# State-space and memory-attention mixer with a 32-expert top-4 feed-forward layer

A Trainium2 kernel in Tile, and a series of changes to it. Each change is traced through the code, then its result is given.

The kernel mixes a state-space branch with attention over a memory, applies a first layer norm, and routes 256 tokens to 32 experts, four per token. The expert loop is unrolled: each pass loads twelve weight tiles from the 22-slot pool `big`, gathers up to 64 tokens by a one-hot matmul, runs the up and down projections in PSUM banks, and every second pass adds a pair of experts into `acc`. Experts with more than 64 tokens are finished by a runtime `tc.If` holding a `tc.For_i` with three further rounds per expert. The last pair is accumulated in PSUM on top of `acc`, and `finish` applies the second layer norm and stores `out`; it is done again after an overflow. `pin` keeps the tensor, scalar and vector engines in program order where it is used, and Tile's dependency tracking and slot releases order the rest.

## The inputs

The reference program's inputs, by name, type and shape:

~~~text
x: float32 [1, 256, 1024]
mem: float32 [1, 256, 1024]
positions: int32 [1, 256]
mem_w_k: float32 [1024, 256]
mem_w_v: float32 [1024, 256]
l0_w_in: float32 [1024, 1024]
l0_s5_a_re: float32 [48, 64]
l0_s5_a_im: float32 [48, 64]
l0_s5_log_dt: float32 [48]
l0_s5_b_re: float32 [48, 64, 16]
l0_s5_b_im: float32 [48, 64, 16]
l0_s5_c_re: float32 [48, 16, 64]
l0_s5_c_im: float32 [48, 16, 64]
l0_s5_d: float32 [768]
l0_s5_w_glu: float32 [768, 768]
l0_s5_b_glu: float32 [768]
l1_w_in: float32 [1024, 2568]
l1_ml_conv_q: float32 [4, 384]
l1_ml_conv_k: float32 [4, 384]
l1_ml_b_i: float32 [4]
l1_ml_b_f: float32 [4]
l1_ml_norm_g: float32 [768]
l2_w_in: float32 [1024, 2560]
l2_ret_norm_g: float32 [768]
l3_w_in: float32 [1024, 1024]
l3_s5_a_re: float32 [48, 64]
l3_s5_a_im: float32 [48, 64]
l3_s5_log_dt: float32 [48]
l3_s5_b_re: float32 [48, 64, 16]
l3_s5_b_im: float32 [48, 64, 16]
l3_s5_c_re: float32 [48, 16, 64]
l3_s5_c_im: float32 [48, 16, 64]
l3_s5_d: float32 [768]
l3_s5_w_glu: float32 [768, 768]
l3_s5_b_glu: float32 [768]
w_out: float32 [1, 1024, 1024]
ln1_g: float32 [1, 1024]
ln1_b: float32 [1, 1024]
ln2_g: float32 [1, 1024]
ln2_b: float32 [1, 1024]
router_w: float32 [1, 1024, 32]
router_b: float32 [1, 32]
exp_w_gu: float32 [1, 32, 1024, 2048]
exp_b_gu: float32 [1, 32, 2048]
exp_w_down: float32 [1, 32, 1024, 1024]
exp_b_down: float32 [1, 32, 1024]
~~~

## The kernel

This version passes the check below. Parts that the changes do not touch are left out, as marked.

~~~python
import math
from contextlib import ExitStack
import concourse.bass as bass
import concourse.tile as tile
from concourse import mybir
from concourse.masks import make_identity
from concourse._compat import with_exitstack
F32 = mybir.dt.float32
I32 = mybir.dt.int32
U32 = mybir.dt.uint32
AF = mybir.ActivationFunctionType
ALU = mybir.AluOpType
AX = mybir.AxisListType
P = 128
D = 1024
NT = 256
KT = D // P
MIX = 768
NG, NS, NH = 48, 64, 16
Q, NC = 8, 32
NE = 32
CAP = 64
ALPHA = 2.0 ** 0.25
LN_EPS = 1e-5
MISS = 8192.0
NBIG = 22
# ... lines 27 to 32 left out
RND = 12582912.0
# ... lines 34 to 65 left out
):
    nc = tc.nc
    V, S, PE, G, SP = nc.vector, nc.scalar, nc.tensor, nc.gpsimd, nc.sync
    keep = ctx.enter_context(tc.tile_pool(name="keep", bufs=1))
    big = ctx.enter_context(tc.tile_pool(name="big", bufs=NBIG))
    psum = ctx.enter_context(tc.tile_pool(name="psum", bufs=8, space=bass.MemoryType.PSUM))
    dram = ctx.enter_context(tc.tile_pool(name="dram", bufs=1, space=bass.MemoryType.DRAM))
    pre = ExitStack()
    prep = pre.enter_context(tc.tile_pool(name="pre", bufs=1))
    def big_tile(name):
        return big.tile([P, 2048], F32, tag="big", name=name)
    def bank(name):
        return psum.tile([P, 512], F32, tag="ps", name=name)
    def small(name, shape=(P, NG), dt=F32):
        return prep.tile(list(shape), dt, tag=name, name=name)
    def keep_t(name, shape, dt=F32):
        return keep.tile(list(shape), dt, tag=name, name=name)
    last_of = {}
    def pin(ins):
        key = (ins.ins.engine, id(nc.cur_bb.bb))
        if key in last_of:
            tc.add_manual_dep(
                ins.ins, last_of[key],
                mybir.DependencyInfo(mybir.DependencyClass.NoSync, mybir.DependencyReason.DATA), reason="order",
            )
        last_of[key] = ins.ins.name
        return ins
    class Ordered:
        def __init__(self, eng):
            self.eng = eng
        def __getattr__(self, name):
            f = getattr(self.eng, name)
            return f if name == "dma_start" else lambda *a, **k: pin(f(*a, **k))
    S = Ordered(S)
    V = Ordered(V)
    def mm(o, lhsT, rhs, start, stop, shared=False):
        pin(PE.matmul(o, lhsT, rhs, start=start, stop=stop, skip_group_check=shared))
    def tr(o, in_, idn=None):
        pin(PE.transpose(o, in_, ident if idn is None else idn))
    def tt(o, x0, x1, op, eng=None):
        return (eng or V).tensor_tensor(out=o, in0=x0, in1=x1, op=op)
    def ts(o, x0, s1, op0, s2=None, op1=ALU.bypass, eng=None):
        return (eng or V).tensor_scalar(out=o, in0=x0, scalar1=s1, scalar2=s2, op0=op0, op1=op1)
    def stt(o, x0, s, x1, op0, op1):
        return V.scalar_tensor_tensor(out=o, in0=x0, scalar=s, in1=x1, op0=op0, op1=op1)
    ones = keep_t("ones", (P, P))
# ... lines 112 to 114 left out
    def busy(n):
        ps = bank("busy") if n else None
        for _ in range(n):
            mm(ps[:, 0:P], ones, ones, True, True)
# ... lines 119 to 184 left out
    dbg("@xT", None)
    def transposed(name, src):
        t = big_tile(name).rearrange("p (k n) -> p k n", k=KT)
        for i in range(2):
            for k4 in range(2):
                ps = bank(f"{name}{i}{k4}")
                for k in range(4):
                    kt = 4 * k4 + k
                    tr(ps[:, P * k : P * k + P], src[:, i, kt * P : (kt + 1) * P])
                S.copy(t[:, 4 * k4 : 4 * k4 + 4, i * P : (i + 1) * P], ps.rearrange("p (k n) -> p k n", k=4))
        return t
# ... lines 196 to 214 left out
    def together(*chains):
        chains = list(chains)
        while chains:
            chains = [c for c in chains if next(c, chains) is not chains]
    dt, mag, tmp = small("dt"), small("mag"), small("tmp")
    den, num, co_re, co_im = small("den"), small("num"), small("co_re"), small("co_im")
    def denominator():
        yield tt(den, lam_re, lam_re, ALU.mult)
        yield tt(tmp, lam_im, lam_im, ALU.mult)
        yield tt(den, den, tmp, ALU.add)
        yield V.reciprocal(den, den)
    together(dve_exp(dt, par[:, 2, :], "ea"), denominator())
    ang, kf, r1, r2, sgn = small("ang"), small("kf"), small("r1"), small("r2"), small("sgn")
    sn, cs, kh, dl = small("sn"), small("cs"), small("kh"), small("dl")
    def series(o, coef, last):
        yield ts(o, r2, coef[-1], ALU.mult)
        for ck in coef[-2:0:-1]:
            yield stt(o, o, ck, r2, ALU.add, ALU.mult)
        yield stt(o, o, coef[0], last, ALU.add, ALU.mult)
# ... lines 234 to 252 left out
    def sign():
        for _ in range(3):
            yield
        yield ts(kh, kf, 0.5, ALU.mult, RND, ALU.add)
        yield ts(kh, kh, RND, ALU.subtract, -2.0, ALU.mult)
        yield tt(kh, kh, kf, ALU.add)
        yield tt(kh, kh, kh, ALU.mult)
        yield ts(sgn, kh, -2.0, ALU.mult, 1.0, ALU.add)
    def magnitude():
        yield tt(dl, dt, lam_re, ALU.mult)
        yield from dve_exp(mag, dl, "eb")
    together(angle(), sign(), magnitude())
    def cmul(o_re, o_im, x_re, x_im, y_re, y_im, t1, t2):
        tt(t1, x_re, y_re, ALU.mult)
        tt(t2, x_im, y_im, ALU.mult)
        tt(o_re, t1, t2, ALU.subtract)
        tt(t1, x_re, y_im, ALU.mult)
        tt(t2, x_im, y_re, ALU.mult)
        tt(o_im, t1, t2, ALU.add)
# ... lines 272 to 312 left out
    def power(name, j, k0, m):
        gs = slice(16 * j, 16 * j + 16)
        o = big_tile(name)
        for dst, mat, tb in ((o, m[0], tab[0]), (ptmp[j % 2], m[1], tab[1])):
            tt(
                dst.rearrange("p (g k h) -> p g k h", g=16, k=Q),
                mat[:, gs, :].unsqueeze(2).to_broadcast([P, 16, Q, NH]),
                tb[:, gs, k0 : k0 + Q].unsqueeze(3).to_broadcast([P, 16, Q, NH]), ALU.mult,
            )
        tt(o, o, ptmp[j % 2], ALU.add, G)
        return [o[:, P * g : P * g + P] for g in range(16)]
# ... lines 324 to 343 left out
    ud = dram.tile([MIX, NT], F32, tag="ud", name="ud")
# ... lines 345 to 354 left out
    def proj(name, o, lhs_of, rhs_of):
        ps = bank(name)
        for q in range(2):
            for kt in range(KT):
                mm(ps[:, NT * q : NT * q + NT], lhs_of(q, kt), rhs_of(q, kt), kt == 0, kt == KT - 1)
        S.copy(o, ps.rearrange("p (q n) -> p q n", q=2))
# ... lines 361 to 388 left out
    def cmul4(o_re, o_im, x_re, x_im, y_re, y_im, t):
        yield tt(t[0], x_re, y_re, ALU.mult)
        yield tt(t[1], x_im, y_im, ALU.mult)
        yield tt(t[2], x_re, y_im, ALU.mult)
        yield tt(t[3], x_im, y_re, ALU.mult)
        yield tt(o_re, t[0], t[1], ALU.subtract)
        yield tt(o_im, t[2], t[3], ALU.add)
    def sq(o, i_):
        return cmul4(o[:, 0], o[:, 1], i_[:, 0], i_[:, 1], i_[:, 0], i_[:, 1], s4)
# ... lines 398 to 441 left out
    kd = dram.tile([48, row], F32, tag="kd", name="kd")
# ... lines 443 to 461 left out
    SP.dma_start(wr, router_w[0].rearrange("(k p) n -> p k n", p=P))
    bgu = keep_t("bgu", (2 * NE, D))
    for b in range(2):
        SP.dma_start(bgu[NE * b : NE * b + NE, :], b_gu[0, :, D * b : D * b + D])
    dbg("@SM", None)
    scores = []
    for i in range(2):
        sc = [bank(f"sc{i}{e}") for e in range(2)]
        for h2 in range(2):
            for e in range(2):
                pe = slice(64 * e, 64 * e + 64)
                mm(
                    sc[e][:, NT * h2 : NT * h2 + NT], xqT[pe, h2, i * P : (i + 1) * P], kT[pe, h2, :],
                    True, True, True,
                )
        scores.append(sc)
    dbg("@SIN", None)
    s_in = big_tile("s_in")[:, 0:1536].rearrange("p (l n) -> p l n", l=6)
    for r2 in range(3):
        ps = bank(f"sip{r2}")
        for rr in range(2):
            for a in range(2):
                for j in range(4):
                    gl = 2 * (2 * r2 + rr) + a
                    mm(
                        ps[32 * j : 32 * j + 32, 256 * rr : 256 * rr + 256]
                        .rearrange("p (q a s) -> p a q s", q=2, a=2)[:, a],
                        u_sb[:, 12 * j + gl, :], m1t[12 * j + gl].rearrange("p (q s) -> p q s", q=2),
                        rr == 0 and a == 0, True, True,
                    )
        S.copy(s_in[:, 2 * r2 : 2 * r2 + 2, :], ps.rearrange("p (l n) -> p l n", l=2))
    svt = big_tile("sv")
    sv = [svt[:, 768 * q : 768 * q + 768] for q in range(2)]
    for q in range(2):
        dst = sv[q].rearrange("p (j l c) -> p l j c", j=4, l=6)
        for l0, l1 in ((0, 4), (4, 6)):
            ps = bank(f"stp{q}{l0}")
            for n in range(l1 - l0):
                tr(ps[:, P * n : P * n + P], s_in[:, l0 + n, P * q : P * q + P])
            S.copy(dst[:, l0:l1], ps[:, 0 : P * (l1 - l0)].rearrange("p (l j c) -> p l j c", j=4, c=NC))
    dbg("@M2A", None)
    m2 = sum((power(f"m2{j}", j, 1, (ca, cb)) for j in range(3)), [])
    dbg("@SMb", None)
    prob = big_tile("prob").rearrange("p (i h m) -> p i h m", i=2, h=4)
    for i, sc in enumerate(scores):
        mx, sm = small(f"mx{i}", (P, 4)), small(f"sm{i}", (P, 4))
        for e in range(2):
# ... lines 509 to 513 left out
        for hd in range(4):
            S.activation(
                prob[:, i, hd, :], sc[hd % 2][:, NT * (hd // 2) : NT * (hd // 2) + NT], AF.Exp,
                bias=mx[:, hd : hd + 1], scale=0.125, accum_out=sm[:, hd : hd + 1],
            )
        V.reciprocal(sm, sm)
# ... lines 520 to 527 left out
    r8f = r8.rearrange("p r c -> p (r c)")
    for o, x0, x1, op in ((g_re, s_re, s_im, ALU.add), (g_im, s_im, s_re, ALU.subtract)):
        tt(ta, x0, w_re, ALU.mult)
        tt(tb, x1, w_im, ALU.mult)
# ... lines 532 to 536 left out
    def load_wo(k2):
        t = big_tile(f"wo{k2}").rearrange("p (k n) -> p k n", k=2)
        if k2 == 3:
            SP.dma_start(t, w_out[0, MIX:D, :].rearrange("(k p) n -> p k n", p=P))
        elif k2 < 2:
            SP.dma_start(t, ov[0:P, 2 * k2 : 2 * k2 + 2, :])
        else:
            op = ov[P:192].rearrange("r (q e) n -> e r q n", e=2)
            for e in range(2):
                SP.dma_start(t[64 * e : 64 * e + 64], op[e])
        return [t[:, 0, :], t[:, 1, :]]
# ... lines 548 to 552 left out
    def most(t):
        return t.rearrange("p (r c) -> p r c", c=NC)[:, :, 0 : NC - 1]
    for q, y0, y1, op in ((0, w_re, w_im, ALU.subtract), (1, w_im, w_re, ALU.add)):
        tt(most(ta), most(g_re), most(y0), ALU.mult)
        tt(most(tb), most(g_im), most(y1), ALU.mult)
        for a in range(2):
            pa = slice(64 * a, 64 * a + 64)
            tt(xv[64 * q : 64 * q + 64, a, :, 1:NC], most(ta)[pa], most(tb)[pa], op)
    dbg("@VM", None)
    proj("vmp", vm, lambda q, kt: memT[:, kt, P * q : P * q + P], lambda q, kt: wv[:, kt, :])
    dbg("@LGL", None)
    wgl = []
    gv = w_glu.rearrange("(j r) n -> r j n", r=192)
    for k2 in range(3):
        t = big_tile(f"wgl{k2}")[:, 0:1536].rearrange("p (k n) -> p k n", k=2)
        if k2 < 2:
            SP.dma_start(t, gv[0:P, 2 * k2 : 2 * k2 + 2, :])
        else:
            gp = gv[P:192].rearrange("r (q e) n -> e r q n", e=2)
            for e in range(2):
# ... lines 573 to 577 left out
    for i in range(2):
        for m in range(2):
            ps = bank(f"pTp{i}{m}")
            for hd in range(4):
                tr(ps[:, P * hd : P * hd + P], prob[:, i, hd, m * P : (m + 1) * P])
            S.copy(pT[:, m, :, i * P : (i + 1) * P], ps.rearrange("p (h n) -> p h n", h=4))
    pv = bank("pv")
    for h2 in range(2):
        for m in range(2):
            for e in range(2):
                hd = 2 * h2 + e
                mm(
                    pv[64 * e : 64 * e + 64, NT * h2 : NT * h2 + NT], vm[:, m, 64 * hd : 64 * hd + 64],
                    pT[:, m, hd, :], m == 0 and h2 == 0, m == 1, True,
                )
    S.copy(ymem, pv.rearrange("p (q n) -> p q n", q=2))
    for k2 in range(3):
        wo += load_wo(k2)
# ... lines 596 to 598 left out
    def out_mem(i):
        for hf in range(2):
            for q in range(2):
                mm(yp[i][hf], cat[q][:, i * P : (i + 1) * P], wo[q][:, 512 * hf : 512 * hf + 512], q == 0, False)
    out_mem(1)
    dbg("@Yt", None)
    yb = [bank(f"yb{b}") for b in range(3)]
    def y_out(gl, j):
        return yb[gl // 4][32 * j : 32 * j + 32, P * (gl % 4) : P * (gl % 4) + P]
    for gl in range(12):
        for j in range(4):
            mm(
                y_out(gl, j).rearrange("p (t h) -> p t h", h=NH), u_sb[:, 12 * j + gl, :], tj[12 * j + gl],
                gl % 4 == 0, False, True,
            )
    dbg("@Yx", None)
    for gl in range(12):
        for j in range(4):
            mm(
                y_out(gl, j), xs[:, 12 * j + gl, :], m2[12 * j + gl],
                False, True, True,
            )
    dbg("@GEL", None)
# ... lines 622 to 633 left out
    for t4 in range(2):
        ts_ = slice(4 * t4, 4 * t4 + 4)
        ps = bank(f"yTa{t4}")
        for t in range(4):
            tr(ps[:, P * t : P * t + P], yg[:, 4 * t4 + t, 0:8, :].rearrange("p g h -> p (g h)"))
        (S.copy if t4 else V.tensor_copy)(yT_v[:, ts_, 0:4, :], ps.rearrange("p (t q c) -> p t q c", t=4, q=4))
    for t4 in range(2):
        ts_ = slice(4 * t4, 4 * t4 + 4)
        ps = bank(f"yTb{t4}")
        for t in range(4):
            tr(ps[0:64, P * t : P * t + P], yg[:, 4 * t4 + t, 8:12, :].rearrange("p g h -> p (g h)"))
        for e, eng in ((0, V.tensor_copy), (1, S.copy)):
            eng(
                yT_v[64 * e : 64 * e + 64, ts_, 4:6, :],
                ps[0:64, :].rearrange("p (t q e c) -> p e t q c", t=4, q=2, e=2)[:, e],
            )
    bgp = bank("bgp")
    tr(bgp[:, 0:6], bg6, ident[0:6, 0:6])
    bglu = small("bglu", (P, 6))
    V.tensor_copy(bglu, bgp[:, 0:6])
    tr(bgp[:, 8:24], gl16, ident[0:16, 0:16])
    gcol, wg, rb2 = small("gcol", (P, 16)), keep_t("wg", (P, KT, NE)), keep_t("rb2", (1, NE))
    V.tensor_copy(gcol, bgp[:, 8:24])
    tt(wg, wr, gcol[:, 0:KT].unsqueeze(2).to_broadcast([P, KT, NE]), ALU.mult, G)
    rbp = bank("rbp")
    for kt in range(KT):
        mm(rbp[0:1, 0:NE], gcol[:, KT + kt : KT + kt + 1], wr[:, kt, :], kt == 0, False)
    mm(rbp[0:1, 0:NE], ones[0:1, 0:1], rb, False, True)
    V.tensor_copy(rb2, rbp[0:1, 0:NE])
    ymT = big_tile("ymT")[:, 0:1536].rearrange("p (q n) -> p q n", q=6)
    for mq in range(6):
        ps = bank(f"zp{mq}")
        for kq in range(6):
            if mq < 4:
                mm(ps[:, 0:NT], wgl[kq][:, 192 * mq : 192 * mq + P], yT[:, kq, :], kq == 0, kq == 5)
                continue
            for e in range(2):
                c0 = 192 * (2 * (mq - 4) + e) + P
                mm(ps[64 * e : 64 * e + 64, 0:NT], wgl[kq][:, c0 : c0 + 64], yT[:, kq, :], kq == 0, kq == 5, True)
        S.activation(sgm[:, mq % 2, :], ps[:, 0:NT], AF.Sigmoid, bias=bglu[:, mq : mq + 1], scale=1.0)
        tt(ymT[:, mq, :], yT[:, mq, :], sgm[:, mq % 2, :], ALU.mult)
    dbg("ymT", ymT)
    dbg("@OUT", None)
    x_sb = big_tile("x2").rearrange("p (i d) -> p i d", i=2)
    for i in (1, 0):
        SP.dma_start(x_sb[:, i, :], x[0, i * P : (i + 1) * P, :])
    gb = big_tile("gb").rearrange("p (r n) -> p r n", r=2)
    for r, src in enumerate((ln1_g, ln1_b)):
        SP.dma_start(gb[:, r, :], src.rearrange("o n -> (o n)").partition_broadcast(P))
    def norm_stats(half, hf, n):
        st = keep_t(f"st{n}", (P, 2, 6)) if hf == 0 else norm_of[n]
        norm_of[n] = st
        V.bn_stats(st[:, hf, :], half)
    norm_of = {}
    def norm_of_stats(n):
        mv = keep_t(f"mv{n}", (P, 2))
        ve, yv, tv_ = (keep_t(f"{k}{n}", (P, 1)) for k in ("ve", "yv", "tv"))
        sh = keep_t(f"sh{n}", (P, 1), I32)
        V.bn_aggr(mv, norm_of[n])
        ts(ve, mv[:, 1:2], LN_EPS, ALU.add)
        ts(sh, ve.bitcast(I32), 1, ALU.arith_shift_right)
        ts(yv.bitcast(I32), sh, -1.0, ALU.mult, float(0x5F3759DF), ALU.add)
        f = 1.0
        for _ in range(3):
            stt(tv_, yv, ve, yv, ALU.mult, ALU.mult)
            stt(yv, tv_, 3.0 * f * f, yv, ALU.subtract, ALU.mult)
            f = -2.0 * f**3
        ts(yv, yv, 1.0 / f, ALU.mult)
        return mv[:, 0:1], yv
    iota_i, iota_j = small("iota_i", (P, CAP), I32), small("iota_j", (P, NE), I32)
    iota64 = keep_t("iota64", (P, CAP))
    G.iota(iota_i, pattern=[[1, CAP]], base=-int(MISS), channel_multiplier=0)
    G.tensor_copy(iota64, iota_i)
    iota32 = keep_t("iota32", (P, NE))
    G.iota(iota_j, pattern=[[1, NE]], base=0, channel_multiplier=0)
    G.tensor_copy(iota32, iota_j)
    lower = keep_t("lower", (P, P))
    G.affine_select(
        out=lower, in_=ones, compare_op=ALU.is_gt, fill=0.0, base=0, pattern=[[1, P]], channel_multiplier=-1
    )
    h_sb = big_tile("h_sb").rearrange("p (i d) -> p i d", i=2)
    def affine(i, hf, eng):
        hs = slice(512 * hf, 512 * hf + 512)
        tt(h_sb[:, i, hs], x_sb[:, i, hs], gb[:, 0, hs], ALU.mult, eng)
        tt(h_sb[:, i, hs], h_sb[:, i, hs], gb[:, 1, hs], ALU.add, eng)
    cat += [ymT[:, q, :] for q in range(6)]
    for i in range(2):
        for hf in range(2):
            hs = slice(512 * hf, 512 * hf + 512)
            for q in range(2, 8):
                mm(yp[i][hf], cat[q][:, i * P : (i + 1) * P], wo[q][:, hs], False, q == 7)
            stt(x_sb[:, i, hs], x_sb[:, i, hs], ALPHA, yp[i][hf], ALU.mult, ALU.add)
            norm_stats(x_sb[:, i, hs], hf, f"{i}")
        mean, rs = norm_of_stats(f"{i}")
        for hf in range(2):
            hs = slice(512 * hf, 512 * hf + 512)
            ts(x_sb[:, i, hs], x_sb[:, i, hs], mean, ALU.subtract, rs, ALU.mult)
        affine(i, 0, G)
        if i == 0:
            affine(i, 1, G)
    bdt = big_tile("bd")
    bd = bdt[0:NE, 0:D]
    SP.dma_start(bd, b_down[0])
    dbg("@router", None)
    hT = big_tile("hT").rearrange("p (k n) -> p k n", k=KT)
    lg, m8, ix = keep_t("lg", (P, 2, NE)), keep_t("m8", (P, 2, 8)), keep_t("ix", (P, 2, 8), U32)
    ixf, ex, sm2 = keep_t("ixf", (P, 2, 4)), keep_t("ex", (P, 2, 4)), keep_t("sm2", (P, 2))
    oh4, og4 = (bdt[:, D + NT * k : D + NT * k + NT].rearrange("p (i k e) -> p i k e", i=2, e=NE) for k in (1, 2))
    msk, gate, rk = (keep_t(n, (P, 2, NE)) for n in ("msk", "gate", "rk"))
    def logits(i):
        for k4 in range(2):
            ps = bank(f"hTp{i}{k4}")
            for k in range(4):
                kt = 4 * k4 + k
                tr(ps[:, P * k : P * k + P], x_sb[:, i, kt * P : (kt + 1) * P])
            S.copy(hT[:, 4 * k4 : 4 * k4 + 4, i * P : (i + 1) * P], ps.rearrange("p (k n) -> p k n", k=4))
        ps = bank(f"lgp{i}")
        mm(ps[0:NE, 0:P], rb2, ones[0:1, :], True, False)
        for kt in range(KT):
            mm(ps[0:NE, 0:P], wg[:, kt, :], hT[:, kt, i * P : (i + 1) * P], False, kt == KT - 1)
        lgt = bdt[0:NE, D + 768 + P * i : D + 768 + P * i + P]
        S.copy(lgt, ps[0:NE, 0:P])
        return lgt
    def logits_t(i, lgt):
        ps = bank(f"lgq{i}")
        tr(ps[:, 0:NE], lgt, ident[0:NE, 0:NE])
        return ps[:, 0:NE]
    def chosen(i, lgp):
        V.tensor_copy(lg[:, i, :], lgp)
        V.max(out=m8[:, i, :], in_=lg[:, i, :])
        V.max_index(out=ix[:, i, :], in_max=m8[:, i, :], in_values=lg[:, i, :])
        V.tensor_copy(ixf[:, i, :], ix[:, i, 0:4])
        tt(
            oh4[:, i], iota32.unsqueeze(1).to_broadcast([P, 4, NE]), ixf[:, i].unsqueeze(2).to_broadcast([P, 4, NE]),
            ALU.is_equal,
        )
        V.tensor_reduce(out=msk[:, i, :], in_=oh4[:, i].rearrange("p k e -> p e k"), axis=AX.X, op=ALU.add)
    def ranks(i, ps):
        stt(rk[:, i, :], msk[:, i, :], -MISS, ps, ALU.mult, ALU.add)
    def up_bias(n, sel):
        ps = [bank(f"gu{b}_{n}") for b in range(2)]
        for hf in range(2):
            for b in range(2):
                mm(
                    ps[b][64 * hf : 64 * hf + 64, :], sel[b],
                    bgu[NE * b : NE * b + NE, 512 * hf : 512 * hf + 512], True, False, True,
                )
        return ps
    def sel_of(e):
        return [ident[NE * b : NE * b + NE, NE * b + e : NE * b + e + 1].to_broadcast([NE, CAP]) for b in range(2)]
    lg0 = logits(0)
    ps = up_bias("e0", sel_of(0))
# ... lines 786 to 789 left out
    rkp0, rkp1 = bank("rkp0"), bank("rkp1")
    mm(rkp0[:, 0:NE], lower, msk[:, 0, :], True, True)
    ranks(0, rkp0[:, 0:NE])
    busy(2)
    lg1 = logits_t(1, lg1)
    mm(rkp1[:, 0:NE], ones, msk[:, 0, :], True, False, True)
    dbg("@experts", None)
    acc = big_tile("acc").rearrange("p (i d) -> p i d", i=2)
    def acc_init():
        ps = bank("gTp")
        for i in range(2):
            tr(ps[0:NE, P * i : P * i + P], gate[:, i, :])
        gT = bdt[0:NE, D : D + 2 * P].rearrange("p (i t) -> p i t", i=2)
        S.copy(gT, ps[0:NE, 0:NT].rearrange("p (i n) -> p i n", i=2))
        for i in range(2):
            for hf in range(2):
                ps = bank(f"aip{i}{hf}")
                mm(ps, gT[:, i, :], bd[:, 512 * hf : 512 * hf + 512], True, True)
                V.scalar_tensor_tensor(
                    out=acc[:, i, 512 * hf : 512 * hf + 512], in0=h_sb[:, i, 512 * hf : 512 * hf + 512],
                    scalar=ALPHA, in1=ps, op0=ALU.mult, op1=ALU.add,
                )
    pre.close()
    work = ctx.enter_context(tc.tile_pool(name="work", bufs=2))
    def wt(shape, tag, name, dt=F32):
        n = 2 if tag in ("ogT", "y") else 1
        return work.tile(list(shape), dt, tag=tag, name=f"{tag}_{name}", bufs=n)
    def gather(n, rank, base, between=lambda: None):
        oh = wt((P, 2, CAP), "oh", n)
        ps = bank(f"xgp_{n}")
        for i in range(2):
            if i:
                between()
            ts(oh[:, i, :], base, rank[i], ALU.is_equal)
            for kt in range(KT):
                mm(
                    ps[:, CAP * kt : CAP * kt + CAP], h_sb[:, i, kt * P : (kt + 1) * P], oh[:, i, :],
                    kt == 0 and i == 0, i == 1, True,
                )
        xg = wt((P, KT, CAP), "xg", n)
        S.copy(xg, ps.rearrange("p (k c) -> p k c", k=KT))
        return xg
    def slot_gates(og, rank, gt, base):
        for i in range(2):
            ts(og[:, i, :], base, rank[i], ALU.is_equal, gt[i], ALU.mult)
    def gates_t(n, og, k):
        ps = bank(f"ogp_{n}")
        for i in range(2):
            tr(ps[0:k, P * i : P * i + P], og[:, i, 0:k])
        ogT = wt((P, 2, P), "ogT", n)
        S.copy(ogT[0:k], ps[0:k, 0:NT].rearrange("p (i t) -> p i t", i=2))
        return ogT
    def up(ps, xg, w_of):
        for kt in range(KT):
            w = w_of(kt)
            for b in range(2):
                for hf in range(2):
                    mm(
                        ps[b][64 * hf : 64 * hf + 64, :], xg[:, kt, :],
                        w[:, D * b + 512 * hf : D * b + 512 * hf + 512], False, kt == KT - 1, True,
                    )
    def act(n, ps):
        xl_, xr = wt((P, 512), "xl", n), wt((P, 512), "xr", n)
        sg = wt((P, 512), "sg", n)
        V.tensor_scalar(out=xl_, in0=ps[0], scalar1=7.0, scalar2=None, op0=ALU.min)
        S.activation(sg, xl_, AF.Sigmoid, scale=1.702)
        V.tensor_scalar(out=xr, in0=ps[1], scalar1=7.0, scalar2=-7.0, op0=ALU.min, op1=ALU.max)
        V.scalar_tensor_tensor(out=xr, in0=xr, scalar=1.0, in1=xl_, op0=ALU.add, op1=ALU.mult)
        V.tensor_tensor(out=xr, in0=xr, in1=sg, op=ALU.mult)
        return xr
    def act_t(n, a):
        ps = bank(f"atp_{n}")
        for c in range(4):
            tr(ps[:, P * c : P * c + P], a[:, P * c : P * c + P])
        at = wt((P, 512), "xl", f"t{n}")
        S.copy(at, ps)
        at = at.rearrange("p (c s) -> p c s", c=4)
        return at
    def down(n, at, w_of, y):
        ps = bank(f"dn_{n}")
        for kk in range(KT):
            w = w_of(kk)
            for dh in range(2):
                mm(
                    ps[64 * dh : 64 * dh + 64, :], at[:, kk % 4, 64 * (kk // 4) : 64 * (kk // 4) + 64],
                    w[:, 512 * dh : 512 * dh + 512], kk == 0, kk == KT - 1, True,
                )
        for dh, eng in ((0, V.tensor_copy), (1, S.copy)):
            eng(y[:, 512 * dh : 512 * dh + 512], ps[64 * dh : 64 * dh + 64, :])
    def combine(n, y, ogT, done=lambda i, dh: None):
        for i in range(2):
            for dh in range(2):
                ps = bank(f"cb{i}{dh}_{n}")
                ds_ = slice(512 * dh, 512 * dh + 512)
                mm(ps, ogT[:, i, :], y[:, ds_], True, True)
                last_of["acc"] = tt(acc[:, i, ds_], acc[:, i, ds_], ps, ALU.add).ins.name
                done(i, dh)
    def load_gu(n, src, kt):
        t = big_tile(f"gu{kt}_{n}")
        SP.dma_start(t, src[kt * P : (kt + 1) * P, :])
        return t
    def load_down(n, src, k2):
        t = big_tile(f"dn{k2}_{n}").rearrange("p (k n) -> p k n", k=2)
        SP.dma_start(t, src[2 * k2 * P : (2 * k2 + 2) * P, :].rearrange("(k p) n -> p k n", p=P))
        return [t[:, 0, :], t[:, 1, :]]
    def gather_of(e, *between):
        return gather(f"e{e}", [rk[:, i, e : e + 1] for i in range(2)], iota64, *between)
    def slot_gates_of(e):
        slot_gates(
            og[:, :, CAP * (e % 2) : CAP * (e % 2) + CAP], [rk[:, i, e : e + 1] for i in range(2)],
            [gate[:, i, e : e + 1] for i in range(2)], iota64,
        )
    def rest_of_ranks():
        chosen(1, lg1)
        mm(rkp1[:, 0:NE], lower, msk[:, 1, :], False, True, True)
        ranks(1, rkp1[:, 0:NE])
        busy(3)
    xg = gather_of(0, rest_of_ranks)
    V = nc.vector
    for i in range(2):
        tt(ex[:, i, :], m8[:, i, 0:4], m8[:, i, 0:1].to_broadcast([P, 4]), ALU.subtract)
        S.activation(ex[:, i, :], ex[:, i, :], AF.Exp, accum_out=sm2[:, i : i + 1])
    V.reciprocal(sm2, sm2)
    tt(ex, ex, sm2.unsqueeze(2).to_broadcast([P, 2, 4]), ALU.mult)
    tt(og4, oh4, ex.unsqueeze(3).to_broadcast([P, 2, 4, NE]), ALU.mult)
    for i in range(2):
        V.tensor_reduce(out=gate[:, i, :], in_=og4[:, i].rearrange("p k e -> p e k"), axis=AX.X, op=ALU.add)
    og = wt((P, 2, 2 * CAP), "og", "e0")
    slot_gates_of(0)
    cnt_f = keep_t("cnt_f", (1, 1))
    dbg("rk", rk)
    dbg("gate", gate)
    def gb2_of(n):
        rows2 = big_tile(f"rows2_{n}")[0:2, 0:D]
        for r, src in enumerate((ln2_g, ln2_b)):
            SP.dma_start(rows2[r : r + 1, :], src)
        return big_tile(f"gb2_{n}").rearrange("p (r n) -> p r n", r=2), rows2
    def spread_gb2(n, gb2, rows2):
        for r in range(2):
            for hf in range(2):
                hs = slice(512 * hf, 512 * hf + 512)
                bc = bank(f"bc{r}{hf}_{n}")
                mm(bc, ident[0:2, r : r + 1].to_broadcast([2, P]), rows2[:, hs], True, True)
                S.copy(gb2[:, r, hs], bc)
    def finish(n, src, gb2, early):
        o = big_tile(f"o_{n}").rearrange("p (i d) -> p i d", i=2)
        for i in range(2):
            for hf in range(2):
                early(i, hf)
                norm_stats(src[i][hf], hf, f"{i}")
            mean, rs = norm_of_stats(f"{i}")
            nb = keep_t(f"nb{i}", (P, 1))
            stt(nb, mean, -1.0, rs, ALU.mult, ALU.mult)
            for hf in (1, 0):
                hs = slice(512 * hf, 512 * hf + 512)
                oh = o[:, i, hs]
                if hf:
                    S.activation(oh, src[i][hf], AF.Identity, bias=nb, scale=rs)
                    tt(oh, oh, gb2[:, 0, hs], ALU.mult, G)
                    tt(oh, oh, gb2[:, 1, hs], ALU.add, V if i else G)
                else:
                    stt(oh, src[i][hf], mean, gb2[:, 0, hs], ALU.subtract, ALU.mult)
                    stt(oh, oh, rs, gb2[:, 1, hs], ALU.mult, ALU.add)
            for hf in range(2):
                hs = slice(512 * hf, 512 * hf + 512)
                (SP if hf else S).dma_start(out[0, i * P : (i + 1) * P, hs], o[:, i, hs])
    y = last = None
    for e in range(NE):
        if e == NE - 2:
            gb2, rows2 = gb2_of("e")
        gu = [load_gu(f"e{e}", w_gu[0, e], kt) for kt in range(KT)]
        dn = []
        for k2 in range(4):
            dn += load_down(f"e{e}", w_down[0, e], k2)
        if e == NE - 1:
            cnt = wt((1, 1), "cnt", "cnt", I32)
            tc.add_manual_dep(
                V.tensor_copy(cnt, cnt_f).ins, last_of["acc"],
                mybir.DependencyInfo(mybir.DependencyClass.NoSync, mybir.DependencyReason.DATA), reason="order",
            )
            fullest = nc.values_load(cnt, min_val=0, max_val=NT)
        up(ps, xg, lambda kt: gu[kt])
        if e == 0:
            for i in range(2):
                mm(rkp0[0:1, NE : 2 * NE], ones[:, 0:1], msk[:, i, :], i == 0, i == 1, True)
            V.tensor_reduce(out=cnt_f, in_=rkp0[0:1, NE : 2 * NE], axis=AX.X, op=ALU.max)
            acc_init()
        if e == NE - 2:
            spread_gb2("e", gb2, rows2)
        if e == NE - 1:
            accp = [[bank(f"accp{i}{hf}") for hf in range(2)] for i in range(2)]
            for i in range(2):
                for hf in range(2):
                    mm(accp[i][hf], ident, acc[:, i, 512 * hf : 512 * hf + 512], True, False)
        a = act(f"e{e}", ps)
        if e % 2 == 0:
            y = wt((P, D), "y", f"e{e}")
        if last is not None:
            combine(*last)
            last = None
        if e + 1 < NE:
            if e % 2:
                ogT = gates_t(f"e{e}", og, P)
                og = wt((P, 2, 2 * CAP), "og", f"e{e + 1}")
            xg = gather_of(e + 1)
            slot_gates_of(e + 1)
        elif e % 2:
            ogT = gates_t(f"e{e}", og, P)
        at = act_t(f"e{e}", a)
        if e + 1 < NE:
            ps = up_bias(f"e{e + 1}", sel_of(e + 1))
        down(f"e{e}", at, lambda kk: dn[kk], y[64 * (e % 2) : 64 * (e % 2) + 64, :])
        if e % 2:
            last = (f"e{e}", y, ogT)
    _, y, ogT = last
    finish(
        "e", accp, gb2,
        lambda i, hf: mm(accp[i][hf], ogT[:, i, :], y[:, 512 * hf : 512 * hf + 512], False, True),
    )
    for i in range(2):
        for hf in range(2):
            S.copy(acc[:, i, 512 * hf : 512 * hf + 512], accp[i][hf])
    with tc.If(fullest > CAP):
        ecur, pidx = keep_t("ecur", (P, 1)), keep_t("pidx", (P, 1))
        pidx_i, tidx = keep_t("pidx_i", (P, 1), I32), keep_t("tidx", (P, 1), I32)
        G.iota(pidx_i, pattern=[[0, 1]], base=0, channel_multiplier=1)
        V.tensor_scalar(out=tidx, in0=pidx_i, scalar1=31, scalar2=None, op0=ALU.bitwise_and)
        V.tensor_copy(pidx, tidx)
        V.memset(ecur, 0.0)
        with tc.For_i(0, NE, 1) as e:
            eoh, esel = wt((P, NE), "eoh", "f"), wt((P, 1), "esel", "f")
            V.tensor_scalar(out=eoh, in0=iota32, scalar1=ecur, scalar2=None, op0=ALU.is_equal)
            V.tensor_tensor(out=esel, in0=pidx, in1=ecur, op=ALU.is_equal)
            er, eg, et = wt((P, 2), "er", "f"), wt((P, 2), "eg", "f"), wt((P, 2, NE), "et", "f")
            eb = eoh.unsqueeze(1).to_broadcast([P, 2, NE])
            V.tensor_tensor(out=et, in0=rk, in1=eb, op=ALU.mult)
            V.tensor_reduce(out=er, in_=et, axis=AX.X, op=ALU.add)
            V.tensor_tensor(out=et, in0=gate, in1=eb, op=ALU.mult)
            V.tensor_reduce(out=eg, in_=et, axis=AX.X, op=ALU.add)
            sel = [esel[NE * b : NE * b + NE, :].to_broadcast([NE, CAP]) for b in range(2)]
            for rnd in range(1, NT // CAP):
                base = wt((P, CAP), "base", f"b{rnd}")
                ts(base, iota64, float(CAP * rnd), ALU.add)
                og = wt((P, 2, 2 * CAP), "og", f"f{rnd}")
                erank = [er[:, i : i + 1] for i in range(2)]
                xg = gather(f"f{rnd}", erank, base)
                slot_gates(og[:, :, 0:CAP], erank, [eg[:, i : i + 1] for i in range(2)], base)
                ogT = gates_t(f"f{rnd}", og, CAP)
                gsrc = w_gu[0, bass.ds(e, 1)].rearrange("o k n -> (o k) n")
                dsrc = w_down[0, bass.ds(e, 1)].rearrange("o k n -> (o k) n")
                ps = up_bias(f"f{rnd}", sel)
                up(ps, xg, lambda kt: load_gu(f"f{rnd}", gsrc, kt))
                a = act(f"f{rnd}", ps)
                dn = []
                for k2 in range(4):
                    dn += load_down(f"f{rnd}", dsrc, k2)
                y = wt((P, D), "y", f"f{rnd}")
                down(f"f{rnd}", act_t(f"f{rnd}", a), lambda kk: dn[kk], y[0:CAP, :])
                combine(f"f{rnd}", y[0:CAP, :], ogT[0:CAP])
            V.tensor_scalar(out=ecur, in0=ecur, scalar1=1.0, scalar2=None, op0=ALU.add)
    with tc.If(fullest > CAP):
        gb2, rows2 = gb2_of("f")
        spread_gb2("f", gb2, rows2)
        finish(
            "f", [[acc[:, i, 512 * hf : 512 * hf + 512] for hf in range(2)] for i in range(2)], gb2,
            lambda i, hf: None,
        )
_INS = [
    'x', 'mem', 'mem_w_k', 'mem_w_v', 'l0_w_in', 'l0_s5_a_re', 'l0_s5_a_im', 'l0_s5_log_dt', 'l0_s5_b_re',
    'l0_s5_b_im', 'l0_s5_c_re', 'l0_s5_c_im', 'l0_s5_d', 'l0_s5_w_glu', 'l0_s5_b_glu', 'w_out', 'ln1_g', 'ln1_b',
    'ln2_g', 'ln2_b', 'router_w', 'router_b', 'exp_w_gu', 'exp_b_gu', 'exp_w_down', 'exp_b_down',
]
_OUTS = [((1, 256, 1024), 'float32')]
def kernel(**inputs):
    import numpy as _np
    import concourse.bacc as _bacc
    import concourse.tile as _tile
    from concourse import mybir as _mybir
    from concourse.bass_utils import run_bass_kernel_spmd as _run
    nc = _bacc.Bacc("TRN2", target_bir_lowering=False, num_devices=1)
    arrays, args = {}, []
    for name in _INS:
        a = _np.ascontiguousarray(inputs[name])
        arrays[f"in_{name}_dram"] = a
        args.append(nc.dram_tensor(f"in_{name}_dram", a.shape, _mybir.dt.from_np(a.dtype), kind="ExternalInput").ap())
    for i, (shape, dtype) in enumerate(_OUTS):
        dt = _mybir.dt.from_np(_np.dtype(dtype))
        args.append(nc.dram_tensor(f"out_{i}_dram", shape, dt, kind="ExternalOutput").ap())
    with _tile.TileContext(nc) as tc:
        kernel_body(tc, *args)
    r = _run(nc, [arrays], core_ids=[0])
# ... lines 1081 to 1083 left out
~~~

## The check

Each version is built for the chip and then run in the instruction-level simulator with its race detector on. The run must end, and the outputs must be finite and agree with the reference within bounds. A version can fail by a data race (a PSUM bank conflict among them), a semaphore race, a deadlock, NaN or inf, wrong values, a read of memory that it has not written, or a refusal by the build. The simulator fills memory that was never written with NaN and refuses most reads of bytes that still belong to an earlier tile. Tile gives a tile its slot at its first write; tiles of one tag take their slots in the order in which the code first writes them, while other ready work may be reordered; a deadlock over slots is found when the kernel is built.

## Change 1, to the kernel above

~~~diff
--- before.py
+++ after.py
@@ -678,12 +678,18 @@
     for i in (1, 0):
         SP.dma_start(x_sb[:, i, :], x[0, i * P : (i + 1) * P, :])
     gb = big_tile("gb").rearrange("p (r n) -> p r n", r=2)
+    def spread(o, src):
+        for r in range(2):
+            for hf in range(2):
+                ps = bank(f"{o.name}{r}{hf}")
+                mm(ps, ident[0:2, r : r + 1].to_broadcast([2, P]), src[:, 512 * hf : 512 * hf + 512], True, True)
+                S.copy(o[:, r, 512 * hf : 512 * hf + 512], ps)
     for r, src in enumerate((ln1_g, ln1_b)):
         SP.dma_start(gb[:, r, :], src.rearrange("o n -> (o n)").partition_broadcast(P))
-    def norm_stats(half, hf, n):
+    def norm_stats(pre_, hf, n):
         st = keep_t(f"st{n}", (P, 2, 6)) if hf == 0 else norm_of[n]
         norm_of[n] = st
-        V.bn_stats(st[:, hf, :], half)
+        V.bn_stats(st[:, hf, :], pre_[:, 512 * hf : 512 * hf + 512])
     norm_of = {}
     def norm_of_stats(n):
         mv = keep_t(f"mv{n}", (P, 2))
@@ -723,8 +729,8 @@
             for q in range(2, 8):
                 mm(yp[i][hf], cat[q][:, i * P : (i + 1) * P], wo[q][:, hs], False, q == 7)
             stt(x_sb[:, i, hs], x_sb[:, i, hs], ALPHA, yp[i][hf], ALU.mult, ALU.add)
-            norm_stats(x_sb[:, i, hs], hf, f"{i}")
-        mean, rs = norm_of_stats(f"{i}")
+            norm_stats(x_sb[:, i, :], hf, f"a{i}")
+        mean, rs = norm_of_stats(f"a{i}")
         for hf in range(2):
             hs = slice(512 * hf, 512 * hf + 512)
             ts(x_sb[:, i, hs], x_sb[:, i, hs], mean, ALU.subtract, rs, ALU.mult)
@@ -919,44 +925,8 @@
     cnt_f = keep_t("cnt_f", (1, 1))
     dbg("rk", rk)
     dbg("gate", gate)
-    def gb2_of(n):
-        rows2 = big_tile(f"rows2_{n}")[0:2, 0:D]
-        for r, src in enumerate((ln2_g, ln2_b)):
-            SP.dma_start(rows2[r : r + 1, :], src)
-        return big_tile(f"gb2_{n}").rearrange("p (r n) -> p r n", r=2), rows2
-    def spread_gb2(n, gb2, rows2):
-        for r in range(2):
-            for hf in range(2):
-                hs = slice(512 * hf, 512 * hf + 512)
-                bc = bank(f"bc{r}{hf}_{n}")
-                mm(bc, ident[0:2, r : r + 1].to_broadcast([2, P]), rows2[:, hs], True, True)
-                S.copy(gb2[:, r, hs], bc)
-    def finish(n, src, gb2, early):
-        o = big_tile(f"o_{n}").rearrange("p (i d) -> p i d", i=2)
-        for i in range(2):
-            for hf in range(2):
-                early(i, hf)
-                norm_stats(src[i][hf], hf, f"{i}")
-            mean, rs = norm_of_stats(f"{i}")
-            nb = keep_t(f"nb{i}", (P, 1))
-            stt(nb, mean, -1.0, rs, ALU.mult, ALU.mult)
-            for hf in (1, 0):
-                hs = slice(512 * hf, 512 * hf + 512)
-                oh = o[:, i, hs]
-                if hf:
-                    S.activation(oh, src[i][hf], AF.Identity, bias=nb, scale=rs)
-                    tt(oh, oh, gb2[:, 0, hs], ALU.mult, G)
-                    tt(oh, oh, gb2[:, 1, hs], ALU.add, V if i else G)
-                else:
-                    stt(oh, src[i][hf], mean, gb2[:, 0, hs], ALU.subtract, ALU.mult)
-                    stt(oh, oh, rs, gb2[:, 1, hs], ALU.mult, ALU.add)
-            for hf in range(2):
-                hs = slice(512 * hf, 512 * hf + 512)
-                (SP if hf else S).dma_start(out[0, i * P : (i + 1) * P, hs], o[:, i, hs])
     y = last = None
     for e in range(NE):
-        if e == NE - 2:
-            gb2, rows2 = gb2_of("e")
         gu = [load_gu(f"e{e}", w_gu[0, e], kt) for kt in range(KT)]
         dn = []
         for k2 in range(4):
@@ -974,13 +944,6 @@
                 mm(rkp0[0:1, NE : 2 * NE], ones[:, 0:1], msk[:, i, :], i == 0, i == 1, True)
             V.tensor_reduce(out=cnt_f, in_=rkp0[0:1, NE : 2 * NE], axis=AX.X, op=ALU.max)
             acc_init()
-        if e == NE - 2:
-            spread_gb2("e", gb2, rows2)
-        if e == NE - 1:
-            accp = [[bank(f"accp{i}{hf}") for hf in range(2)] for i in range(2)]
-            for i in range(2):
-                for hf in range(2):
-                    mm(accp[i][hf], ident, acc[:, i, 512 * hf : 512 * hf + 512], True, False)
         a = act(f"e{e}", ps)
         if e % 2 == 0:
             y = wt((P, D), "y", f"e{e}")
@@ -1001,14 +964,7 @@
         down(f"e{e}", at, lambda kk: dn[kk], y[64 * (e % 2) : 64 * (e % 2) + 64, :])
         if e % 2:
             last = (f"e{e}", y, ogT)
-    _, y, ogT = last
-    finish(
-        "e", accp, gb2,
-        lambda i, hf: mm(accp[i][hf], ogT[:, i, :], y[:, 512 * hf : 512 * hf + 512], False, True),
-    )
-    for i in range(2):
-        for hf in range(2):
-            S.copy(acc[:, i, 512 * hf : 512 * hf + 512], accp[i][hf])
+    combine(*last)
     with tc.If(fullest > CAP):
         ecur, pidx = keep_t("ecur", (P, 1)), keep_t("pidx", (P, 1))
         pidx_i, tidx = keep_t("pidx_i", (P, 1), I32), keep_t("tidx", (P, 1), I32)
@@ -1047,13 +1003,22 @@
                 down(f"f{rnd}", act_t(f"f{rnd}", a), lambda kk: dn[kk], y[0:CAP, :])
                 combine(f"f{rnd}", y[0:CAP, :], ogT[0:CAP])
             V.tensor_scalar(out=ecur, in0=ecur, scalar1=1.0, scalar2=None, op0=ALU.add)
-    with tc.If(fullest > CAP):
-        gb2, rows2 = gb2_of("f")
-        spread_gb2("f", gb2, rows2)
-        finish(
-            "f", [[acc[:, i, 512 * hf : 512 * hf + 512] for hf in range(2)] for i in range(2)], gb2,
-            lambda i, hf: None,
-        )
+    dbg("@ln2", None)
+    rows2 = big_tile("rows2")[0:2, 0:D]
+    for r, src in enumerate((ln2_g, ln2_b)):
+        SP.dma_start(rows2[r : r + 1, :], src)
+    gb2 = big_tile("gb2").rearrange("p (r n) -> p r n", r=2)
+    spread(gb2, rows2)
+    for i in range(2):
+        o = big_tile(f"o{i}")[:, 0:D]
+        for hf in range(2):
+            norm_stats(acc[:, i, :], hf, f"b{i}")
+        mean, rs = norm_of_stats(f"b{i}")
+        for hf in range(2):
+            hs = slice(512 * hf, 512 * hf + 512)
+            stt(acc[:, i, hs], acc[:, i, hs], mean, gb2[:, 0, hs], ALU.subtract, ALU.mult)
+            stt(o[:, hs], acc[:, i, hs], rs, gb2[:, 1, hs], ALU.mult, ALU.add)
+            (SP if hf else S).dma_start(out[0, i * P : (i + 1) * P, hs], o[:, hs])
 _INS = [
     'x', 'mem', 'mem_w_k', 'mem_w_v', 'l0_w_in', 'l0_s5_a_re', 'l0_s5_a_im', 'l0_s5_log_dt', 'l0_s5_b_re',
     'l0_s5_b_im', 'l0_s5_c_re', 'l0_s5_c_im', 'l0_s5_d', 'l0_s5_w_glu', 'l0_s5_b_glu', 'w_out', 'ln1_g', 'ln1_b',
~~~

The change replaces the `finish` calls with `combine(*last)` into `acc` and one unconditional layer norm after the overflow block, which loads `rows2` and fills `gb2` through a new `spread`. Two things are to be checked: whether `o.name` in `spread` resolves for the rearranged `gb2`, and whether `acc` holds every expert's contribution, conditional ones included, when the last `norm_stats` calls read it.

`gb2` is `big_tile("gb2").rearrange("p (r n) -> p r n", r=2)`, a view that carries its tile's handle, and the handle holds the name. `spread` uses that string only to label four banks. All banks share tag `"ps"`, so the label chooses no slot, and each bank takes one start-and-stop `mm` and one `S.copy`. `o.name` resolves, and four of eight banks suffice.

`combine(*last)` runs at even `e` from 2 to 30, fifteen times. The pair saved at `e` = 31 is the sixteenth and is added ahead of `with tc.If(fullest > CAP):`. Overflow rounds add into the same `acc` inside that block. `norm_stats(acc[:, i, :], hf, f"b{i}")` comes after it and reads the tile they wrote, so it sees all 32 experts.

`rows2`, `gb2`, `o0` and `o1` are first written after the overflow loads of tag `"big"`, so they take no slot ahead of the loop; with `acc` they need five of 22. `bn_stats` gets 512 columns per call, and four stores cover `out` once.

Verdict: it passes the check.

Result: the version passed the check.

## Change 2, to the kernel above

~~~diff
--- before.py
+++ after.py
@@ -919,19 +919,7 @@
     cnt_f = keep_t("cnt_f", (1, 1))
     dbg("rk", rk)
     dbg("gate", gate)
-    def gb2_of(n):
-        rows2 = big_tile(f"rows2_{n}")[0:2, 0:D]
-        for r, src in enumerate((ln2_g, ln2_b)):
-            SP.dma_start(rows2[r : r + 1, :], src)
-        return big_tile(f"gb2_{n}").rearrange("p (r n) -> p r n", r=2), rows2
-    def spread_gb2(n, gb2, rows2):
-        for r in range(2):
-            for hf in range(2):
-                hs = slice(512 * hf, 512 * hf + 512)
-                bc = bank(f"bc{r}{hf}_{n}")
-                mm(bc, ident[0:2, r : r + 1].to_broadcast([2, P]), rows2[:, hs], True, True)
-                S.copy(gb2[:, r, hs], bc)
-    def finish(n, src, gb2, early):
+    def finish(n, src, early):
         o = big_tile(f"o_{n}").rearrange("p (i d) -> p i d", i=2)
         for i in range(2):
             for hf in range(2):
@@ -956,7 +944,10 @@
     y = last = None
     for e in range(NE):
         if e == NE - 2:
-            gb2, rows2 = gb2_of("e")
+            rows2 = big_tile("rows2")[0:2, 0:D]
+            for r, src in enumerate((ln2_g, ln2_b)):
+                SP.dma_start(rows2[r : r + 1, :], src)
+            gb2 = big_tile("gb2").rearrange("p (r n) -> p r n", r=2)
         gu = [load_gu(f"e{e}", w_gu[0, e], kt) for kt in range(KT)]
         dn = []
         for k2 in range(4):
@@ -975,7 +966,12 @@
             V.tensor_reduce(out=cnt_f, in_=rkp0[0:1, NE : 2 * NE], axis=AX.X, op=ALU.max)
             acc_init()
         if e == NE - 2:
-            spread_gb2("e", gb2, rows2)
+            for r in range(2):
+                for hf in range(2):
+                    hs = slice(512 * hf, 512 * hf + 512)
+                    bc = bank(f"bc{r}{hf}")
+                    mm(bc, ident[0:2, r : r + 1].to_broadcast([2, P]), rows2[:, hs], True, True)
+                    S.copy(gb2[:, r, hs], bc)
         if e == NE - 1:
             accp = [[bank(f"accp{i}{hf}") for hf in range(2)] for i in range(2)]
             for i in range(2):
@@ -1003,7 +999,7 @@
             last = (f"e{e}", y, ogT)
     _, y, ogT = last
     finish(
-        "e", accp, gb2,
+        "e", accp,
         lambda i, hf: mm(accp[i][hf], ogT[:, i, :], y[:, 512 * hf : 512 * hf + 512], False, True),
     )
     for i in range(2):
@@ -1047,12 +1043,8 @@
                 down(f"f{rnd}", act_t(f"f{rnd}", a), lambda kk: dn[kk], y[0:CAP, :])
                 combine(f"f{rnd}", y[0:CAP, :], ogT[0:CAP])
             V.tensor_scalar(out=ecur, in0=ecur, scalar1=1.0, scalar2=None, op0=ALU.add)
-    with tc.If(fullest > CAP):
-        gb2, rows2 = gb2_of("f")
-        spread_gb2("f", gb2, rows2)
         finish(
-            "f", [[acc[:, i, 512 * hf : 512 * hf + 512] for hf in range(2)] for i in range(2)], gb2,
-            lambda i, hf: None,
+            "f", [[acc[:, i, 512 * hf : 512 * hf + 512] for hf in range(2)] for i in range(2)], lambda i, hf: None
         )
 _INS = [
     'x', 'mem', 'mem_w_k', 'mem_w_v', 'l0_w_in', 'l0_s5_a_re', 'l0_s5_a_im', 'l0_s5_log_dt', 'l0_s5_b_re',
~~~

The change fills `gb2` once, at `e == NE - 2`, and moves the overflow `finish("f", ...)` into the first `tc.If(fullest > CAP)`, after the `For_i`. Two things are to be checked: whether `gb2` keeps its `big` slot and contents through the weight loads of the `For_i`, and whether `finish("f", ...)`, in the same `If`, reads `acc` only after every `combine` of the loop.

`gb2` is first written at `e == NE - 2` by four `S.copy` calls. Its last readers are now in the overflow `finish`, which stands behind `with tc.For_i(0, NE, 1) as e:` in the same `tc.If`. A slot returns after its tile's last reader, so `gb2` keeps both slot and contents across the loop.

The loop body first-writes 3 rounds × (8 + 4) = 36 tiles of tag `"big"`. That is more than 22, so the body needs every slot its own operands leave: 22 less `h_sb` and `acc`, which is 20. A control-flow block is scheduled as one unit and starts with all of them free. `rows2` and the first `o` are released by then, yet `acc`, `h_sb` and `gb2` leave 19.

At the second place, `finish` reads the `acc` that `combine` writes in the loop, so it is correctly ordered behind the loop. That closes the circle: the loop waits for the twentieth slot, `gb2` holds it until `finish` has read it, and `finish` waits for the loop.

Verdict: it deadlocks.

Result: the version deadlocked.

~~~text
DeadlockException: Deadlock detected!
Tile gu0_f1_5733 (needed by I-5672, BassTileLoopBlock from kernel.py::1015) is waiting for a slot of tag 'big' of pool 'big' (bufs=22); only 3 of that tag's slots are held (by acc_1386, gb2_5333, h_sb_1225), but this control-flow block can't start until as many are free as its body uses.
If the tiles on a line above must be live at the same time, raise bufs= for their tag or give some of them another tag.
  line 1070, in kernel: with _tile.TileContext(nc) as tc:
~~~

## Change 3, to the kernel above

This one passes the check and is taken as given; later changes start from it.

~~~diff
--- before.py
+++ after.py
@@ -975,7 +975,12 @@
             V.tensor_reduce(out=cnt_f, in_=rkp0[0:1, NE : 2 * NE], axis=AX.X, op=ALU.max)
             acc_init()
         if e == NE - 2:
-            spread_gb2("e", gb2, rows2)
+            for r in range(2):
+                for hf in range(2):
+                    hs = slice(512 * hf, 512 * hf + 512)
+                    bc = bank(f"bc{r}{hf}")
+                    mm(bc, ident[0:2, r : r + 1].to_broadcast([2, P]), rows2[:, hs], True, True)
+                    S.copy(gb2[:, r, hs], bc)
         if e == NE - 1:
             accp = [[bank(f"accp{i}{hf}") for hf in range(2)] for i in range(2)]
             for i in range(2):
~~~

## Change 4, on top of change 3

~~~diff
--- before.py
+++ after.py
@@ -919,20 +919,7 @@
     cnt_f = keep_t("cnt_f", (1, 1))
     dbg("rk", rk)
     dbg("gate", gate)
-    def gb2_of(n):
-        rows2 = big_tile(f"rows2_{n}")[0:2, 0:D]
-        for r, src in enumerate((ln2_g, ln2_b)):
-            SP.dma_start(rows2[r : r + 1, :], src)
-        return big_tile(f"gb2_{n}").rearrange("p (r n) -> p r n", r=2), rows2
-    def spread_gb2(n, gb2, rows2):
-        for r in range(2):
-            for hf in range(2):
-                hs = slice(512 * hf, 512 * hf + 512)
-                bc = bank(f"bc{r}{hf}_{n}")
-                mm(bc, ident[0:2, r : r + 1].to_broadcast([2, P]), rows2[:, hs], True, True)
-                S.copy(gb2[:, r, hs], bc)
-    def finish(n, src, gb2, early):
-        o = big_tile(f"o_{n}").rearrange("p (i d) -> p i d", i=2)
+    def finish(n, src, early):
         for i in range(2):
             for hf in range(2):
                 early(i, hf)
@@ -956,7 +943,10 @@
     y = last = None
     for e in range(NE):
         if e == NE - 2:
-            gb2, rows2 = gb2_of("e")
+            rows2 = big_tile("rows2")[0:2, 0:D]
+            for r, src in enumerate((ln2_g, ln2_b)):
+                SP.dma_start(rows2[r : r + 1, :], src)
+            gb2 = big_tile("gb2").rearrange("p (r n) -> p r n", r=2)
         gu = [load_gu(f"e{e}", w_gu[0, e], kt) for kt in range(KT)]
         dn = []
         for k2 in range(4):
@@ -1007,8 +997,9 @@
         if e % 2:
             last = (f"e{e}", y, ogT)
     _, y, ogT = last
+    o = big_tile("o").rearrange("p (i d) -> p i d", i=2)
     finish(
-        "e", accp, gb2,
+        "e", accp,
         lambda i, hf: mm(accp[i][hf], ogT[:, i, :], y[:, 512 * hf : 512 * hf + 512], False, True),
     )
     for i in range(2):
@@ -1053,11 +1044,8 @@
                 combine(f"f{rnd}", y[0:CAP, :], ogT[0:CAP])
             V.tensor_scalar(out=ecur, in0=ecur, scalar1=1.0, scalar2=None, op0=ALU.add)
     with tc.If(fullest > CAP):
-        gb2, rows2 = gb2_of("f")
-        spread_gb2("f", gb2, rows2)
         finish(
-            "f", [[acc[:, i, 512 * hf : 512 * hf + 512] for hf in range(2)] for i in range(2)], gb2,
-            lambda i, hf: None,
+            "f", [[acc[:, i, 512 * hf : 512 * hf + 512] for hf in range(2)] for i in range(2)], lambda i, hf: None
         )
 _INS = [
     'x', 'mem', 'mem_w_k', 'mem_w_v', 'l0_w_in', 'l0_s5_a_re', 'l0_s5_a_im', 'l0_s5_log_dt', 'l0_s5_b_re',
~~~

The change removes `gb2_of` and `spread_gb2`, fills `gb2` once at `e == NE - 2`, and allocates one `o` that both `finish` calls write. Two things are to be checked: whether `gb2` keeps its slot and values through the `For_i` until the second `tc.If`, and whether the second `finish` writes `o` only while `o` still owns its slot and after the first stores to `out` have read it.

`gb2` is first written at `e == NE - 2`, and its last readers are in the `finish` of the second `tc.If`. A slot returns after its tile's last reader, so `gb2` keeps slot and values across the first `tc.If`, which holds the `For_i`.

`o` is now one tile. The first `finish` writes it, four stores to `out` read it, and the second `finish` writes it again; tracked accesses order those writes behind the stores. Being one tile, it also owns its slot until the last stores, across the first `tc.If`.

That block first-writes 3 × (8 + 4) = 36 tiles of tag `"big"`, each by a `SP.dma_start`. 36 is more than 22, so it needs all that its operands `h_sb` and `acc` leave, 22 − 2 = 20, and starts as one unit with those free. `acc`, `h_sb`, `gb2` and `o` leave 18; either addition alone would leave 19. The two slots return after the second `finish`, which reads the `acc` that the first block writes and so waits for that block, while the block waits for the slots. Nothing moves.

Verdict: it deadlocks.

Result: the version deadlocked.

~~~text
DeadlockException: Deadlock detected!
Tile gu0_f1_5733 (needed by I-5663, BassTileConditionalBlock from kernel.py::1008) is waiting for a slot of tag 'big' of pool 'big' (bufs=22); only 4 of that tag's slots are held (by acc_1386, gb2_5333, h_sb_1225, o_5598), but this control-flow block can't start until as many are free as its body uses.
If the tiles on a line above must be live at the same time, raise bufs= for their tag or give some of them another tag.
  line 1071, in kernel: with _tile.TileContext(nc) as tc:
~~~
